# A change to a kernel

A Trainium2 kernel in raw Bass. Each change is traced through the code before it is run; then its result is given, and at the end why.

## The inputs

From the reference program:

~~~python
D_MODEL = 1024
BATCH = 1
SEQ = 512
DEPTH = 1
EPS = 1e-6
CHUNK = 128
SSD_INNER = D_MODEL
SSD_HEADDIM = 64
SSD_HEADS = SSD_INNER // SSD_HEADDIM
SSD_GROUPS = 2
SSD_STATE = 128
SSD_CONV = 4
SSD_CONV_DIM = SSD_INNER + 2 * SSD_GROUPS * SSD_STATE
LRU_WIDTH = D_MODEL
LRU_BLOCKS = 4
LRU_BLOCK = LRU_WIDTH // LRU_BLOCKS
LRU_CONV = 4
LRU_C = 8.0
RET_HEADS = 4
RET_QK_DIM = D_MODEL // (2 * RET_HEADS)
RET_V_DIM = D_MODEL // RET_HEADS
RET_WIDTH = RET_HEADS * RET_V_DIM
ROPE_BASE = 10000.0
FFN_DIM = 3 * D_MODEL
FFN_CONV = 3
N_BRANCHES = 3
IN_SPLITS = (SSD_INNER, SSD_CONV_DIM, SSD_HEADS, LRU_WIDTH, LRU_WIDTH,
             RET_HEADS * RET_QK_DIM, RET_HEADS * RET_QK_DIM, RET_WIDTH, RET_WIDTH,
             N_BRANCHES * D_MODEL)
IN_PROJ_DIM = sum(IN_SPLITS)
DEPTH_2 = 2
N_A_LAYERS = DEPTH_2 // 2
N_B_LAYERS = DEPTH_2 - N_A_LAYERS
D_FF = 2816
FFN_HALF = 0.5
MEM_TOKENS = 256
MEM_HEADS = 4
MEM_HEAD_DIM = 64
MEM_WIDTH = MEM_HEADS * MEM_HEAD_DIM
def setup_inputs(seed=0):
    out = dict(first_inputs(seed))
    for name, value in second_inputs(seed + 1).items():
        if name != "x":
            out[name + "_2"] = value
    return out
def setup_inputs(seed=0):
    import zlib
    import numpy as np
    out = dict(_drawn_inputs(seed))
    spreads = {}
    factors = {'ssd_conv_b': 2.708,
     'ssd_norm': 3.94,
     'lru_b_a': 8.0,
     'lru_b_i': 8.0,
     'norm_ffn': 2.726,
     'ffn_conv_b': 3.8,
     'mem_norm_g_2': 8.0,
     'g_mem_q_2': 8.0,
     'g_mem_k_2': 8.0,
     'g_q_lora_2': 8.0,
     'g_q_nope_2': 8.0,
     'g_q_rope_2': 8.0,
     'kv_norm_g_2': 8.0,
     'g_ckv_2': 8.0,
     'g_k_nope_2': 8.0,
     'g_k_rope_2': 8.0}
    for name, (base, spread) in spreads.items():
        noise = np.random.default_rng([zlib.crc32(name.encode()), seed]).standard_normal(out[name].shape)
        drawn = base * np.exp(spread * noise) if base else spread * noise
        out[name] = __import__('jax').numpy.asarray(drawn.astype(out[name].dtype))
    for name, factor in factors.items():
        out[name] = (out[name] * factor).astype(out[name].dtype)
    return out
~~~

## The kernel

This version passes the check below. Parts that the changes do not touch are left out, as marked.

~~~python
from contextlib import ExitStack
import numpy as np
import concourse.bass as bass
from concourse import mybir
F32 = mybir.dt.float32
F32R = mybir.dt.float32r
I32 = mybir.dt.int32
ALU = mybir.AluOpType
ACT = mybir.ActivationFunctionType
AX = mybir.AxisListType
P = 128
S = 512
D = 1024
DT = D // P
# ... lines 15 to 17 left out
RAW, HL = 4, 2
BANKS = 4
AUX = 4
SSD_HEADS, SSD_P, SSD_GROUPS = 16, 64, 2
XBC = 12
LRU_BLOCKS, LRU_C = 4, 8.0
RET_HEADS, RET_DK = 4, 128
# ... lines 25 to 30 left out
WIDTH = [S - P * c for c in range(CH)]
BANK_CHUNKS = [(5, (0,)), (6, (1, 3)), (7, (2,))]
OFF = [0, WIDTH[0], WIDTH[0] + WIDTH[1] + WIDTH[3], WIDTH[0] + WIDTH[1]]
CAUSAL = sum(WIDTH)
STAGES = [
    ("lru_x", 8, 8, 0), ("gate1", 8, 8, 0), ("lru", 12, 24, 8), ("xbc", 12, 12, 0), ("dt", 1, 1, 0),
    ("br1", 8, 8, 8), ("ssd_y", 8, 16, 8), ("z", 8, 8, 8), ("v", 8, 8, 0), ("br0", 8, 8, 8),
    ("qk", 8, 8, 0), ("g", 8, 8, 0), ("ret_y", 8, 16, 8), ("br2", 8, 8, 8),
# ... lines 39 to 43 left out
    ("mla_in", 5, 5, 0), ("ukv", 3, 12, 0), ("v_turned", 0, 6, 0), ("uq", 5, 9, 0), ("mem1", 4, 4, 0), ("wo1", 8, 8, 8),
    ("s1b_in", 44, 44, 22), ("s1b_out", 24, 8, 8),
]
class Stage:
    def __init__(self, n, t, s, panels, tiles, units):
        self.n, self.t, self.s, self.panels, self.tiles, self.units = n, t, s, panels, tiles, units
def schedule():
    out, n, t, s = {}, 0, 0, 0
    for name, panels, tiles, units in STAGES:
        out[name] = Stage(n, t, s, panels, tiles, units)
# ... lines 54 to 60 stand in the diff
    return any(a <= n <= b for a, b in POOL_RUNS.values())
def split_count(n):
    return sum(split_by_pool(m) == split_by_pool(n) for m in range(n + 1))
def split_runs():
    edges = sorted({0, PANELS, *(a for a, _ in POOL_RUNS.values()), *(b + 1 for _, b in POOL_RUNS.values())})
    return [(a, b - 1) for a, b in zip(edges, edges[1:])]
ROUNDS = [["k0", "k1"], ["k2", "k3"], ["k4", "k5"], ["mq0_1", "mq1_1"], ["q0", "q1"], ["q2", "q3"], ["q4", "q5"],
          ["qr0", "qr1"], ["mk0_1", "mk1_1"], ["qr2"]]
SMALL_NORMS = [(f"m{w}{j}_0", 1, MEM_D, c, False, (2, 3)) for w, c in (("k", MEM), ("q", S)) for j in range(2)]
SMALL_NORMS += [("ckv", 2, 2 * P, S, False, (0, 1, 2, 3)), ("krope", 1, 64, S, False, (0, 1, 2, 3)),
# ... lines 71 to 76 left out
def small_norms():
    out, squared, rotation = {}, {True: DT, False: 0}, 0
    for rooted, (name, tiles, dim, cols, by_scalar, slots) in enumerate(SMALL_NORMS):
        n = SmallNorm()
        n.tiles, n.dim, n.cols, n.by_scalar, n.heads = tiles, dim, cols, by_scalar, P // dim if dim < P else 1
# ... lines 82 to 84 left out
        first = 8 * (rooted % 8)
        n.stats = slice(first, first + n.heads * cols // P)
# ... lines 87 to 90 left out
VECS = [
    ("norm_mix", 8), ("ssd_conv_w", 48), ("ssd_conv_b", 12), ("ssd_dt_bias", 1), ("ssd_a_log", 1), ("ssd_d", 8),
    ("ssd_norm", 8), ("lru_conv_w", 32), ("lru_conv_b", 8), ("lru_b_a", 8), ("lru_b_i", 8), ("lru_lambda", 8),
# ... lines 94 to 98 left out
VCOL = {name: sum(n for _, n in VECS[:i]) for i, (name, _) in enumerate(VECS)}
NVEC = sum(n for _, n in VECS)
MATS = ["ident", "ones", "neg_upper", "neg_lower", "pair_turn", "half_turn", "ones64"]
def at(c, i, step):
    return c if i is None else i * step + c
def pick(buf, c, i, step):
    if i is None:
        return buf[:, c]
    return buf[:, bass.ds(i * step + c, 1)].rearrange("p a n -> p (a n)")
def col(vec, c, i, step):
    return vec[:, c:c + 1] if i is None else vec[:, bass.ds(i * step + c, 1)]
class Attention:
    def __init__(self, sems, heads, chunks, u0, t0, width, scale, pairs, probs, p_tok, scores, turned, outs, lag, stat,
# ... lines 112 to 114 left out
        self.heads, self.chunks, self.u0, self.t0, self.width, self.scale = heads, chunks, u0, t0, width, scale
# ... lines 116 to 121 left out
    def due(self, u, more):
        at_unit = [self.per_head * (hd + 1) + self.lag + more for hd in range(self.heads)]
        return [hd for hd, x in enumerate(at_unit) if x == u or u == self.n - 1 < x]
    def columns(self, u, which, e=None):
        c = self.stat + 4 * which + u * self.chunks % 4
        return slice(c, c + self.chunks) if e is None else slice(c + e, c + e + 1)
# ... lines 128 to 142 left out
def build(nc, A, out):
    with ExitStack() as ctx:
        def sb(stack, name, shape, dt=F32):
            return stack.enter_context(nc.sbuf_tensor(name, shape, dt))
        def sem(name):
            return ctx.enter_context(nc.semaphore(name))
# ... lines 149 to 151 left out
        h_hi = sb(ctx, "h_hi", [P, DT, S], F32R)
        h_lo = sb(ctx, "h_lo", [P, DT, S], F32R)
        x = sb(ctx, "x", [P, DT, S])
        stage = sb(ctx, "stage", [P, 2, S])
        tmp = sb(ctx, "tmp", [P, 4, S])
        cpad = sb(ctx, "cpad", [P, 2, S + 4])
        acc = sb(ctx, "acc", [P, S])
        rstd = sb(ctx, "rstd", [P, S])
        vec = sb(ctx, "vec", [P, NVEC])
# ... lines 161 to 163 left out
        small = sb(ctx, "small", [P, 164])
        mat = {name: mats[:, j] for j, name in enumerate(MATS)}
        with ExitStack() as one:
            with ExitStack() as r1:
                xb = sb(r1, "xb", [P, DT, S])
                xb_hi = sb(r1, "xb_hi", [P, DT, S], F32R)
                xb_lo = sb(r1, "xb_lo", [P, DT, S], F32R)
            with ExitStack() as r1:
                xbc = sb(r1, "xbc", [P, XBC, S])
# ... lines 173 to 185 left out
            with ExitStack() as r2:
                br_hi = sb(r2, "br_hi", [P, DT, S], F32R)
                br_lo = sb(r2, "br_lo", [P, DT, S], F32R)
                with ExitStack() as r3:
                    sg = sb(r3, "sg", [P, DT, S])
# ... lines 191 to 200 left out
            spare = sb(one, "spare", [P, 2, S])
# ... lines 202 to 229 left out
                    k_nope = sb(a, "k_nope", [P, MLA_HEADS, S])
                    v_mla = sb(a, "v_mla", [P, CH, MLA_HEADS * P])
                    with ExitStack() as b:
                        mem_x1 = sb(b, "mem_x1", [P, DT, MEM])
                    with ExitStack() as b:
                        q_rope = sb(b, "q_rope", [P, MLA_HEADS // 2, S])
                with ExitStack() as a:
                    mem_probs = sb(a, "mem_probs", [P, 2, S])
                    mem_p_tok = sb(a, "mem_p_tok", [P, 2, MEM // P, S])
        ps = ctx.enter_context(nc.psum_tensor("ps", [P, 8, S], F32))
# ... lines 240 to 245 stand in the diff
        mem_k1, mem_v1 = (spare[:, j].rearrange("p (a n) -> p a n", n=MEM) for j in range(2))
        mem_vt1 = rstd[:].rearrange("p (a n) -> p a n", n=MEM)
        cq_hi, cq_lo = h_hi[:, 0:3], h_lo[:, 0:3]
        H2 = F2 - DT
        h2_hi, h2_lo = mid_hi[:, H2:], mid_lo[:, H2:]
        class Joined:
            def __init__(self, first, last):
                self.first, self.last = first, last
            def __getitem__(self, at):
                return self.first[:, at[1]] if at[1] < H2 else self.last[:, at[1] - H2]
# ... lines 256 to 269 left out
        drained = sem("drained")
        posted = sem("posted")
        conv_done = sem("conv_done")
# ... lines 273 to 285 left out
        lru_gate = sem("lru_gate")
        lam_ready = sem("lam_ready")
# ... lines 288 to 315 left out
        mem_att = [
            Attention(mem_sems, MEM_HEADS, 2, 0, 0, all_keys, MEM_D ** -0.5, True, probs, p_tok, (ps[:, 5], ps[:, 6]),
                      (ps[:, 7],), (ps[:, 4],), 1, 80, lambda t: (cat_hi[:, CONV_T + t], cat_lo[:, CONV_T + t])),
            Attention(mem_sems, MEM_HEADS, 2, MEM_HEADS * CH // 2, MEM_HEADS // 2, all_keys, MEM_D ** -0.5, True, mem_probs,
                      mem_p_tok, (ps[:, 2], ps[:, 3]), (ps[:, 1],), (ps[:, 0],), 1, 80,
                      lambda t: (h_hi[:, MLA_HEADS + t], h_lo[:, MLA_HEADS + t]))]
# ... lines 322 to 324 left out
        mla_first = Attention(mla_sems, BESIDE, 1, 0, 0, causal_keys, QK_DIM ** -0.5, False, probs, p_tok,
                              (ps[:, 5], ps[:, 6]), (ps[:, 7],), (ps[:, 4],), 1, 144, lambda t: (h_hi[:, t], h_lo[:, t]))
        mla_rest = Attention(mla_sems, MLA_HEADS - BESIDE, 1, BESIDE * CH, BESIDE, causal_keys, QK_DIM ** -0.5, False, probs,
                             p_tok, (ps[:, 5], ps[:, 6], ps[:, 2], ps[:, 3]), (ps[:, 7], ps[:, 1]),
                             (ps[:, 0], ps[:, 4]), 2, 144, lambda t: (h_hi[:, BESIDE + t], h_lo[:, BESIDE + t]))
# ... lines 330 to 333 left out
        eps_col = small[:, 160:161]
        whole = [(5, 0), (6, 0), (7, 0), (6, WIDTH[1])]
        def bank(t):
            return ps[:, t % BANKS]
        def vcol(name, c, i=None, step=0):
            return col(vec, VCOL[name] + c, i, step)
        CV = {"lru_x": 0, "xbc": 8, "f1_in": 20}
# ... lines 341 to 369 left out
        def _(sp):
            wst = A["wstream"]
            sp.dma_start(vec[:, 0:DT], A["vec"][:, 0:DT]).then_inc(gain_loaded, 16)
# ... lines 373 to 378 left out
            sp.dma_start(vec[:, DT:], A["vec"][:, DT:]).then_inc(const_loaded, 16)
            for n in range(2, RAW):
                sp.dma_start(raw[:, n], wst[n]).then_inc(w_loaded[n], 16)
            def load(n, i=None):
                sp.wait_ge(lo_of(n), at(split_count(n), i, RAW))
                src = wst[n + RAW] if i is None else wst[bass.ds(i * RAW + (n + RAW), 1)].rearrange("a p n -> (a p) n")
                sp.dma_start(raw[:, n % RAW], src).then_inc(w_loaded[n % RAW], 16)
# ... lines 386 to 396 left out
        def _(pool):
# ... lines 398 to 410 left out
            pool.wait_ge(posted, ST["br0"].s + 8)
            pool.dma_start(rope_r[:], A["rope_r"]).then_inc(side_loaded, 16)
            pool.wait_ge(side_loaded, 16)
            pool.dma_start(tmp[:], A["ret_decay"]).then_inc(side_loaded, 16)
            pool.wait_ge(side_loaded, 32)
            split_run("retention")
            for c in range(DT):
                pool.wait_ge(posted, ST["br2"].s + c + 1)
# ... lines 419 to 437 left out
        def _(pe):
# ... lines 439 to 449 left out
            def bank_free(t, i=None, step=0):
                if t >= BANKS:
                    pe.wait_ge(drained, at(t - BANKS + 1, i, step))
# ... lines 453 to 468 left out
            def gemm(name, hi, lo, ready=None, ktiles=KB, groups=None, after_first=None, more=None,
                     between=None):
                st, parts = ST[name], -(-ktiles // KB)
                def body(i, o):
                    first = i is not None or o == 0
                    for b in range(4):
                        for part in range(parts):
                            start = first and b == 0
                            tile_part(st.n + (4 * o + b) * parts + part, st.t + 4 * o + b, hi, lo, part, parts, ktiles,
                                      i, 4 * parts, 4, ready if start else None, more=more if start else None,
                                      between=between if start else None)
                        if after_first and i is None and o == b == 0:
                            after_first()
                if groups is None:
                    repeat(pe, name, 4, body, peel=after_first is not None)
                for o in groups or ():
                    body(None, o)
            def h_tile(k):
                return hs[0] - DT + k + 1
            def norm_sum(ready, value, cols=S, tiles=DT):
# ... lines 489 to 491 left out
                nc.tensor.matmul(ps[:, AUX, 0:cols], ONES, acc[:, 0:cols], start=True, stop=True).then_inc(ss_done, 1)
                norms[0] += 1
                hs[0] += tiles
            def late_sum(two=False):
                late[0] += DT
                norm_sum(tile_squared, late[0], tiles=0)
                if two:
                    nc.tensor.matmul(ps[:, AUX + 1], ONES, spare[:, 0], start=True, stop=True).then_inc(ss_done, 1)
# ... lines 500 to 522 left out
            def spread_norms(*names):
                for name in names:
# ... lines 525 to 527 left out
                    for c in range(n.cols // P):
                        for head in range(n.heads):
                            rows = slice(P // n.heads * head, P // n.heads * (head + 1))
# ... lines 531 to 538 left out
            def memory_sum(value):
                pe.wait_ge(acc_ready, value)
                nc.tensor.matmul(aux_tile()[:, 0:MEM], ONES, acc[:, 0:MEM], start=True, stop=True).then_inc(aux_done, 1)
# ... lines 542 to 551 left out
            def att_start(a, score, tiles):
                pe.wait_ge(aux_used, aux[0])
                pe.wait_ge(rms_done, norms[0])
                pe.wait_ge(drained, tiles)
# ... lines 556 to 588 left out
            gemm("gate1", h_hi, h_lo, (h_ready, h_tile))
            st, conv0 = ST["lru"], 0
            pe.wait_ge(const_loaded, 32)
            for b in range(LRU_BLOCKS):
                n, t = st.n + 3 * b, st.t + 6 * b
                pe.wait_ge(lo_of(n), split_count(n))
                pe.wait_ge(conv_done, conv0 + 2 * b + 2)
# ... lines 596 to 643 left out
            for hd in range(SSD_HEADS):
# ... lines 645 to 647 left out
                t, rows = st.t + 2 * p, slice(SSD_P * (hd % 2), SSD_P * (hd % 2) + SSD_P)
# ... lines 649 to 662 left out
            gemm("br0", br_hi, br_lo, (h_ready, h_tile))
            gemm("qk", h_hi, h_lo)
            for j in range(DT):
                tile_part(ST["g"].n + j, ST["g"].t + j, h_hi, h_lo, 0, 1, KB)
                dst = aux_tile()
                pe.wait_ge(drained, ST["qk"].t + j + 1)
                nc.tensor.matmul(dst, mat["pair_turn"], qk[:, j], start=True, stop=True).then_inc(aux_done, 1)
                dst = aux_tile()
                pe.wait_ge(drained, ST["v"].t + j + 1)
# ... lines 672 to 711 left out
            def memory_turned(drained_to, v_in):
                for j in range(2):
                    pe.wait_ge(drained, drained_to - 1 + j)
# ... lines 715 to 768 left out
            gemm("s1a_in0", h_hi, h_lo, new_x("s0b_out"), after_first=late_sum)
# ... lines 770 to 773 left out
            gemm("s1a_in", h_hi, h_lo)
            gemm("s1a_out", mid_hi, mid_lo, (posted, lambda k: ST["s1a_in0"].s + k + 1), F2)
            st = ST["mla_in"]
            for j in range(5):
                tile_part(st.n + j, st.t + j, h_hi, h_lo, 0, 1, KB, ready=new_x("s1a_out") if j == 0 else None)
# ... lines 779 to 784 left out
            for g in range(3):
# ... lines 786 to 788 left out
                for m in range(4):
                    bank_free(t + m)
                    for k in range(2):
                        mm = three(bank(t + m), *blocks(n, 2 * m + k), lat_hi[:, k], lat_lo[:, k], k == 0, k == 1)
# ... lines 793 to 798 left out
            for hd in range(MLA_HEADS):
                t = ST["v_turned"].t + hd
                bank_free(t)
                pe.wait_ge(drained, ST["ukv"].t + 2 * hd + 2)
                for c in range(CH):
                    mm = nc.tensor.transpose(bank(t)[:, P * c:P * c + P], q_nope[:, hd, P * c:P * c + P], IDENT)
# ... lines 805 to 809 left out
            for g in range(5):
                n, t = st.n + g, st.t + 2 * g
                pe.wait_ge(lo_of(n), split_count(n))
                for m in range(min(2, st.tiles - 2 * g)):
                    bank_free(t + m)
                    for k in range(3):
                        mm = three(bank(t + m), *blocks(n, 3 * m + k), cq_hi[:, k], cq_lo[:, k], k == 0, k == 2)
# ... lines 817 to 821 left out
            for j in range(4):
                tile_part(ST["mem1"].n + j, ST["mem1"].t + j, mem1_hi, mem1_lo, 0, 1, KB, ready=(h_ready, h_tile), cols=MEM)
# ... lines 824 to 831 left out
            pe.wait_ge(drained, ST["wo1"].t)
# ... lines 833 to 838 left out
            def mla_score(dst, unit):
                hd, lc = unit // CH, unit % CH
                w, q = P * (lc + 1), slice(P * lc, P * lc + P)
# ... lines 842 to 864 left out
            gemm("wo1", h_hi, h_lo, (mla_rest.pv_taken, lambda k: min(max(k + 1, MLA_HEADS - 1), MLA_HEADS)),
                 more=(mem_att[1].pv_taken, lambda k: mem_att[1].t0 + k - MLA_HEADS + 1 if k >= MLA_HEADS else 0),
                 groups=(0, 1))
            ffn("s1b", new_x("wo1"), h=(h2_hi, h2_lo), mid=(Joined(mid_hi, h_hi), Joined(mid_lo, h_lo)))
        @block.scalar
        def _(act):
            norms, aux = [0], [0]
            def split(n, i=None, step=0):
                if n >= PANELS:
                    return
                r = n % RAW
                act.wait_ge(w_loaded[r], at(16 * (n // RAW + 1), i, 4 * step))
# ... lines 877 to 885 stand in the diff
                return stage[:, s % 2]
            def gemm(name, dst, func=ACT.Copy, parts=1, groups=None):
                st = ST[name]
                def body(i, o):
                    for b in range(4):
                        for part in range(parts):
                            n = st.n + (4 * o + b) * parts + part
                            split(n + 1, i, 4 * parts)
                        drain(n, st.t + 4 * o + b, dst(4 * o + b, i), i, 4 * parts, 4, func)
                if groups is None:
                    repeat(act, name, 4, body)
                for o in groups or ():
                    body(None, o)
            def to_stage(name):
                return lambda c, i: stage_slot(ST[name].s + c, i, 4)
            def to_pad(name):
                def room(c, i):
                    cv = CV[name] + c
                    if cv >= 2:
                        act.wait_ge(conv_done, at(cv - 1, i, 4))
                    return cpad[:, cv % 2, 4:]
                return room
            def root(dim=D, cols=S, dst=rstd):
                act.wait_ge(ss_done, norms[0] + 1)
                nc.scalar.activation(dst[:, 0:cols], ps[:, AUX, 0:cols], ACT.Sqrt, bias=eps_col, scale=1.0 / dim)\
                    .then_inc(rms_done, 1)
                norms[0] += 1
            def square(name, tile):
                n = NORM[name]
                nc.scalar.activation(tmp[:, n.slots[0], 0:n.cols], tile, ACT.Square).then_inc(act_squared, 1)
            def roots(*names):
                for name in names:
# ... lines 918 to 920 left out
                    nc.scalar.activation(small[:, n.stats], ps[:, AUX + (aux[0] - 1) % 4, 0:n.stats.stop - n.stats.start],
                                         ACT.Sqrt, bias=eps_col, scale=1.0 / n.dim).then_inc(small_rms, 1)
            def memory_root(r):
                aux[0] += 1
                act.wait_ge(aux_done, aux[0])
                nc.scalar.activation(r[:, 0:MEM], ps[:, AUX + (aux[0] - 1) % 4, 0:MEM], ACT.Sqrt, bias=eps_col,
                                     scale=1.0 / D).then_inc(mem_rms, 1)
            def att_copy(a, u):
                w, hd, q = a.width(u), u // a.per_head, P * a.chunks * (u % a.per_head)
                act.wait_ge(a.pt_done, a.u0 + u + 1)
                src = a.turned[u % len(a.turned)][:, 0:a.chunks * w]
                nc.scalar.activation(a.p_tok[:, hd % 2, 0:w // P, q:q + P * a.chunks],
                                     src.rearrange("p (c n) -> p c n", n=P * a.chunks), ACT.Copy).then_inc(a.pt_copied, 1)
            def att_unit(a, u):
# ... lines 935 to 938 left out
                for e in range(a.chunks):
                    ins = nc.scalar.activation(a.prob(u)[:, w * e:w * e + w], a.scores[u % a.ahead][:, w * e:w * e + w],
                                               ACT.Exp, bias=small[:, a.columns(u, 0, e)], scale=a.scale,
                                               accum_out=small[:, a.columns(u, 1, e)])
# ... lines 943 to 948 left out
            split(0)
            for k in range(DT):
                act.wait_ge(x_loaded[k], 16)
                nc.scalar.activation(x_squares[k], x[:, k], ACT.Square).then_inc(act_squared, 1)
            split(1)
            split(2)
            act.wait_ge(consts_ready, 1)
            root()
            nc.scalar.activation(small[0:16, 8:9], vcol("ssd_a_log", 0)[0:16], ACT.Exp).then_inc(sp_exp, 1)
            act.wait_ge(sp_in, 1)
# ... lines 959 to 966 stand in the diff
            for b in range(LRU_BLOCKS):
# ... lines 968 to 984 stand in the diff
                    drain(n + 1 + j, t + 4 + j, stage_slot(st.s + 2 * b + j), func=ACT.Gelu_apprx_tanh)
            st = ST["xbc"]
            pad_of = to_pad("xbc")
            def silu(c, i=None):
                act.wait_ge(conv_done, at(CV["xbc"] + c + 1, i, 4))
                tile = pick(xbc, c, i, 4)
                nc.scalar.activation(tile, tile, ACT.Silu).then_inc(act_done, 1)
            def xbc_body(i, o):
                for b in range(4):
                    c = 4 * o + b
                    split(st.n + c + 1, i, 4)
                    drain(st.n + c, st.t + c, pad_of(c, i), i, 4, 4)
                    if c >= 2:
                        silu(c - 2, i)
            repeat(act, "xbc", 4, xbc_body, peel=True)
# ... lines 1000 to 1003 left out
            drain(n, t, decay[0:16, 0, 0:S], func=ACT.Identity, rows=slice(0, 16), bias=vcol("ssd_dt_bias", 0)[0:16])
            act.wait_ge(sp_in, 2)
            nc.scalar.activation(decay[0:16, 0, S:2 * S], decay[0:16, 0, S:2 * S], ACT.Exp).then_inc(sp_exp, 1)
# ... lines 1007 to 1010 left out
            def pair_out(p):
                dst = stage_slot(st.s + p)
                act.wait_ge(y_done, 2 * p + 2)
                nc.scalar.activation(dst, bank(st.t + 2 * p), ACT.Copy).then_inc(drained, 1)
                drain(st.n + p, st.t + 2 * p + 1, sg[:, p])
            for hd in range(SSD_HEADS):
# ... lines 1017 to 1019 left out
                for b, cs in BANK_CHUNKS:
                    for c in cs:
                        o = OFF[c] - OFF[cs[0]]
                        ins = nc.scalar.activation(decay[:, hd % 2, OFF[c]:OFF[c] + WIDTH[c]], ps[:, b, o:o + WIDTH[c]],
                                                   ACT.Exp, bias=small[:, 80 + 16 * c + hd:81 + 16 * c + hd])
# ... lines 1025 to 1027 left out
                elif hd:
# ... lines 1029 to 1031 left out
            act.wait_ge(drained, st.t + st.tiles)
            for o in range(2):
                half = sg[:, 4 * o:4 * o + 4]
                if o == 0:
                    nc.scalar.activation(half, half, ACT.Sigmoid).then_inc(gate0_ready, 1)
                else:
                    root()
                gemm("v", lambda c, i: pick(sgl, c, i, 4), groups=[o])
                if o == 1:
                    nc.scalar.activation(half, half, ACT.Sigmoid).then_inc(gate0_ready, 1)
            gemm("br0", to_stage("br0"))
            gemm("qk", lambda c, i: pick(qk, c, i, 4))
            st = ST["g"]
            for j in range(DT):
# ... lines 1046 to 1048 left out
                drain(st.n + j, st.t + j, sgl[:, j], func=ACT.Silu)
            st = ST["ret_y"]
            for hd in range(RET_HEADS):
                split(st.n + 2 * hd + 1)
                for j in range(2):
# ... lines 1054 to 1056 left out
                    nc.scalar.activation(dst, bank(t), ACT.Copy).then_inc(drained, 1)
                for j in range(2):
                    k = 2 * hd + j
                    drain(st.n + k, st.t + 4 * hd + 2 + j, qk[:, hd + 4 * j], func=ACT.Sigmoid)
# ... lines 1061 to 1063 left out
            gemm("br2", to_stage("br2"))
            gemm("wo", to_stage("wo"))
            def gates(name, func, ready, first=None):
                st = ST[name]
                early = EARLY.get(name, 0)
                def body(i, o):
                    for pr in range(2):
# ... lines 1071 to 1077 left out
                        nc.scalar.activation(tmp[:, s % 2], tmp[:, s % 2], func).then_inc(act_done, 1)
                repeat(act, name, 4, body, peel=first is not None)
            gates("f1_in", ACT.Gelu_apprx_tanh,
                  lambda c, i: act.wait_ge(conv_done, at(CV["f1_in"] + c + 1, i, 2)), root)
            gemm("f1_out", to_stage("f1_out"), parts=3)
            def silus(name, first=None):
                gates(name, ACT.Silu, lambda c, i: act.wait_ge(drained, at(ST[name].t + 2 * c + 1, i, 4)), first)
# ... lines 1085 to 1087 left out
            def two_roots():
                act.wait_ge(ms_ready, 1)
                nc.scalar.activation(spare[:, 1], spare[:, 1], ACT.Sqrt).then_inc(rms_done, 1)
# ... lines 1091 to 1100 left out
            def memory(l, k, v_in, behind=None):
                st = ST[f"mem{l}"]
                for j in range(4):
                    split(st.n + j + 1)
                    if j == 0:
                        act.wait_ge(drained, st.t)
                    drain(st.n + j, st.t + j, k[:, j] if j < 2 else v_in[:, j - 2], cols=MEM)
# ... lines 1108 to 1136 left out
            for g in range(3):
                split(st.n + g + 1)
                if g == 0:
                    act.wait_ge(drained, st.t)
                for m in range(4):
                    hd = 2 * g + m // 2
                    drain(st.n + g, st.t + 4 * g + m, (q_nope if m % 2 else k_nope)[:, hd])
# ... lines 1144 to 1160 left out
            act.wait_ge(drained, st.t - MLA_HEADS)
            squares_of(0)
            for hd in range(MLA_HEADS):
                act.wait_ge(v_turned, hd + 1)
                nc.scalar.activation(v_mla[:, :, P * hd:P * hd + P],
                                     bank(ST["v_turned"].t + hd).rearrange("p (c n) -> p c n", n=P), ACT.Copy)\
                    .then_inc(drained, 1)
            squares_of(1)
            for g in range(5):
                if g:
                    split(st.n + g + 1)
                for m in range(min(2, st.tiles - 2 * g)):
# ... lines 1173 to 1175 left out
                    drain(st.n + g, st.t + k, q_nope[:, k] if k < MLA_HEADS else q_rope[:, k - MLA_HEADS])
                roots_of(g)
                if g == 2:
                    act.wait_ge(drained, st.t + 6)
                squares_of(g + 2)
            def behind(j):
                roots_of(5 + j)
                if j < 3:
                    act.wait_ge(drained, ST["mem1"].t + j + 1)
# ... lines 1185 to 1199 left out
        def _(dve):
# ... lines 1201 to 1203 left out
            def done(ins):
                steps.up(ins)
                dve.wait_ge(dve_step, steps.value())
            def split(n, i=None, step=0):
                if n >= PANELS or split_by_pool(n):
                    return
                dve.wait_ge(hi_ready, at(n + 1, i, step))
                v.tensor_tensor(w_lo[:, n % HL], raw[:, n % RAW], w_hi[:, n % HL].bitcast(F32), ALU.subtract)\
                    .then_inc(lo_ready, 1)
            def halves(hi, lo, src, sem=None):
                done(v.tensor_copy(hi, src))
                ins = v.tensor_tensor(lo, src, hi.bitcast(F32), ALU.subtract)
                if sem is None:
                    done(ins)
                else:
                    ins.then_inc(sem, 1)
            def drained_tile(t, i=None, step=0):
                dve.wait_ge(drained, at(t + 1, i, step))
# ... lines 1222 to 1235 left out
            def gemm(name, post, nsteps, parts=1, groups=None, before=None):
                st = ST[name]
                def body(i, o):
                    for b in range(4):
                        for part in range(parts):
                            split(st.n + (4 * o + b) * parts + part + 1, i, 4 * parts)
                        if post:
                            drained_tile(st.t + 4 * o + b, i, 4)
                            post(4 * o + b, i)
                        if before:
                            before(4 * o + b)
                if groups is None:
                    repeat(dve, name, 4, body, (steps, 4 * nsteps))
                for o in groups or ():
                    body(None, o)
# ... lines 1251 to 1264 left out
            def scaled(n, t, dst, i=None, step=0, scale=rstd[:]):
                dve.wait_ge(panel_done, at(n + 1, i, step))
                v.tensor_tensor(dst, bank(t), scale, ALU.mult).then_inc(drained, 1)
            def times_gain(hi, lo, src, gain, sem):
# ... lines 1269 to 1271 left out
            def normalise(src, gain, hi, lo, tiles=range(DT), cols=S, r=rstd):
                for k in tiles:
                    h = tmp[:, 2 + k % 2, 0:cols]
                    done(v.scalar_tensor_tensor(out=h, in0=src[:, k], scalar=gain(k), in1=r[:, 0:cols],
                                                op0=ALU.mult, op1=ALU.mult))
                    halves(hi[:, k], lo[:, k], h, h_ready)
            def convolve(dst, src, taps, weight, bias, c, i, step, final, first):
                w = [weight(k, c, i, step) for k in range(taps)]
                if bias is None:
                    done(v.tensor_scalar(dst, src[:, first:first + S], w[0], None, ALU.mult))
                else:
                    done(v.tensor_scalar(dst, src[:, first:first + S], w[0], bias(c, i, step), ALU.mult, ALU.add))
                for k in range(1, taps):
                    ins = v.scalar_tensor_tensor(out=dst, in0=src[:, first + k:first + k + S], scalar=w[k], in1=dst,
                                                 op0=ALU.mult, op1=ALU.add)
# ... lines 1287 to 1290 left out
            def log1p_twice(n, z, w):
                done(v.tensor_scalar(z, n, 2.0, None, ALU.add))
                done(v.reciprocal(z, z))
# ... lines 1294 to 1297 left out
                for k in range(7, 0, -1):
                    done(v.scalar_tensor_tensor(out=n, in0=n, scalar=coef[k], in1=w, op0=ALU.add, op1=ALU.mult))
                done(v.scalar_tensor_tensor(out=n, in0=n, scalar=1.0, in1=z, op0=ALU.add, op1=ALU.mult))
# ... lines 1301 to 1307 left out
            def squares(name, *tiles):
                n = NORM[name]
                for j, tile in enumerate(tiles):
                    v.tensor_tensor(tmp[:, n.slots[j], 0:n.cols], tile, tile, ALU.mult).then_inc(sq_ready, 1)
            def reciprocals(*names):
                for name in names:
# ... lines 1314 to 1316 left out
                    v.reciprocal(small[:, n.stats], small[:, n.stats]).then_inc(aux_used, 1)
            def small_norm(name, tiles, gains):
                r = aux_tile()[:, 0:NORM[name].cols]
# ... lines 1320 to 1324 left out
            def att_max(a, u):
                w = a.width(u)
                dve.wait_ge(a.scored, a.u0 + u + 1)
                done(v.tensor_reduce(small[:, a.columns(u, 3)], a.scores[u % a.ahead][:, 0:a.chunks * w].rearrange(
                    "p (e n) -> p e n", n=w), AX.X, ALU.max))
                v.tensor_scalar(small[:, a.columns(u, 0)], small[:, a.columns(u, 3)], -a.scale, None, ALU.mult)\
                    .then_inc(a.max_ready, 1)
            def att_out(a, tile):
                dve.wait_ge(a.pv_done, a.t0 + tile + 1)
                hi, lo = a.cat(tile)
                halves(hi, lo, a.outs[tile % len(a.outs)], a.pv_taken)
            def att_unit(a, u):
# ... lines 1337 to 1340 left out
                done(v.reciprocal(small[:, a.columns(u, 2)], small[:, a.columns(u, 1)]))
                for e in range(a.chunks):
                    prob = a.prob(u)[:, w * e:w * e + w]
                    ins = v.tensor_scalar(prob, prob, small[:, a.columns(u, 2, e)], None, ALU.mult)
# ... lines 1345 to 1351 left out
            def residual(scale, name, gain, base=None, to=(h_hi, h_lo), old=None):
                st = ST[name]
                def post(c, i):
                    src = stage[:, (st.s + c) % 2]
                    xt = pick(x, c, i, 4)
# ... lines 1357 to 1360 left out
                    ins = v.scalar_tensor_tensor(out=xt, in0=src, scalar=scale, in1=xt if base is None else base[:, c],
                                                 op0=ALU.mult, op1=ALU.add)
# ... lines 1363 to 1366 left out
                    times_gain(pick(to[0], c, i, 4), pick(to[1], c, i, 4), xt, gain(c, i), posted)
                    square_sum(xt, tile_squared)
                return post
            v.memset(cpad[:, :, 0:4], 0.0)
# ... lines 1371 to 1373 left out
            for k in range(DT):
                dve.wait_ge(x_loaded[k], 16)
                times_gain(u_hi[:, k], u_lo[:, k], x[:, k], vcol("norm_mix", k), u_ready)
            split(1)
            dve.wait_ge(ones_loaded, 16)
            dve.wait_ge(const_loaded, 32)
            v.tensor_copy(ident_r[:], mat["ident"])
            v.tensor_copy(neg_r[:, 0], mat["neg_upper"])
            v.tensor_copy(neg_r[:, 1], mat["neg_lower"]).then_inc(consts_ready, 1)
            lam, neg, z, w = (small[:, o:o + 8] for o in (16, 24, 32, 40))
            done(v.tensor_scalar(lam, vec[:, VCOL["lru_lambda"]:VCOL["lru_lambda"] + 8], -1.0, None, ALU.mult))
            minus_abs(neg, lam)
# ... lines 1386 to 1439 stand in the diff
                         lambda c, i, s: vcol("ssd_conv_b", c, i, s), c, i, 4, conv_done, 1)
            gemm("xbc", ssd_in, 3)
            split(ST["dt"].n + 1)
            raw_dt, neg = decay[0:16, 0, 0:S], decay[0:16, 0, S:2 * S]
            drained_tile(ST["dt"].t)
            minus_abs(neg, raw_dt)
            dve.wait_ge(sp_exp, 3)
            log1p_twice(neg, decay[0:16, 1, 0:S], decay[0:16, 1, S:2 * S])
            done(v.scalar_tensor_tensor(out=dt_rows[:, 0], in0=raw_dt, scalar=0.0, in1=neg, op0=ALU.max, op1=ALU.add))
            done(v.tensor_scalar(dt_rows[:, 1], dt_rows[:, 0], small[0:16, 9:10], None, ALU.mult))
            def first_branch(c, i):
                v.tensor_tensor(pick(x, c, i, 4), pick(sg, c, i, 4), stage[:, (ST["br1"].s + c) % 2], ALU.mult)\
                    .then_inc(posted, 1)
            gemm("br1", first_branch, 0)
            for g in range(SSD_GROUPS):
                for cs in ((0,), (1, 3), (2,)):
                    src, o = aux_tile(), 0
                    for c in cs:
                        ins = v.tensor_copy(cb[:, g, OFF[c]:OFF[c] + WIDTH[c]], src[:, o:o + WIDTH[c]])
                        o += WIDTH[c]
                    ins.then_inc(aux_used, 1)
            for c in range(CH):
                rows = slice(OFF[c], OFF[c] + WIDTH[c])
                done(v.tensor_tensor_scan(acs[:, rows], ONES[0:16, 0:1].to_broadcast([16, WIDTH[c]]),
                                          dt_rows[:, 1, P * c:S], 0.0, ALU.mult, ALU.add))
            halves(acs_hi[:], acs_lo[:], acs[:], acs_ready)
            for j in range(DT):
                src = aux_tile()
                v.tensor_copy(xs_tok[:, :, P * j:P * j + P], src.rearrange("p (c n) -> p c n", n=P)).then_inc(aux_used, 1)
            src = aux_tile()
            done(v.tensor_copy(small[:, 16:80], src[:, 0:64]))
            v.tensor_scalar(small[:, 80:144], src[:, 64:128], -1.0, None, ALU.mult).then_inc(aux_used, 1)
            st = ST["ssd_y"]
            def pair_in(p):
                drained_tile(st.t + 2 * p)
                v.scalar_tensor_tensor(out=xbc[:, p], in0=xbc[:, p], scalar=vcol("ssd_d", p), in1=stage[:, (st.s + p) % 2],
                                       op0=ALU.mult, op1=ALU.add).then_inc(posted, 1)
            for hd in range(SSD_HEADS):
                dve.wait_ge(decay_done, 3 * hd + 3)
                g = hd * SSD_GROUPS // SSD_HEADS
                for c in range(CH):
                    rows = slice(OFF[c], OFF[c] + WIDTH[c])
                    ins = v.scalar_tensor_tensor(out=decay[:, hd % 2, rows], in0=decay[:, hd % 2, rows],
                                                 scalar=small[:, 16 + 16 * c + hd:17 + 16 * c + hd], in1=cb[:, g, rows],
# ... lines 1484 to 1489 left out
            def gate_z(c, i):
                y = pick(xbc, c, i, 4)
                done(v.tensor_tensor(y, y, stage[:, (ST["z"].s + c) % 2], ALU.mult))
                square_sum(y, posted)
            def next_branch(name, split_out=False, gate=lambda c, i: pick(sg, c, i, 4)):
                def post(c, i):
                    part, m = tmp[:, 2 + c % 2], pick(x, c, i, 4)
                    done(v.tensor_tensor(part, gate(c, i), stage[:, (ST[name].s + c) % 2], ALU.mult))
                    ins = v.tensor_tensor(m, m, part, ALU.add)
                    if split_out:
                        done(ins)
                        halves(pick(mg_hi, c, i, 4), pick(mg_lo, c, i, 4), m, posted)
# ... lines 1502 to 1507 left out
            gemm("v", None, 0, groups=[1], before=lambda c: normalise(
                xbc, lambda k: vcol("ssd_norm", k), br_hi, br_lo, range(2 * (c - 4), 2 * (c - 4) + 2)))
            dve.wait_ge(gate0_ready, 2)
            gemm("br0", next_branch("br0"), 1)
            gemm("qk", None, 0)
            dve.wait_ge(side_loaded, 32)
            for j in range(DT):
                split(ST["g"].n + j + 1)
                turned = aux_tile()
                scale = 1.0 if j < RET_HEADS else RET_DK ** -0.5
                q = qk[:, j]
                done(v.scalar_tensor_tensor(out=turned, in0=turned, scalar=scale, in1=rope_r[:, 1], op0=ALU.mult, op1=ALU.mult))
                done(v.scalar_tensor_tensor(out=q, in0=q, scalar=scale, in1=rope_r[:, 0], op0=ALU.mult, op1=ALU.mult))
                v.tensor_tensor(q, q, turned, ALU.add).then_inc(aux_used, 1)
                src = aux_tile()
                v.tensor_copy(v_tok[:, :, P * j:P * j + P], src.rearrange("p (c n) -> p c n", n=P)).then_inc(aux_used, 1)
            st = ST["ret_y"]
            def mask(hd):
# ... lines 1526 to 1528 left out
                for c in range(CH):
                    b, o = whole[c]
                    ins = v.tensor_tensor(scores[:, hd % 2, OFF[c]:OFF[c] + WIDTH[c]], ps[:, b, o:o + WIDTH[c]],
                                          tmp[:, hd, 0:WIDTH[c]], ALU.mult)
                ins.then_inc(ret_masked, 1)
            mask(0)
            for hd in range(RET_HEADS):
# ... lines 1536 to 1538 left out
                for j in range(2):
                    k = 2 * hd + j
                    drained_tile(st.t + 4 * hd + j)
                    square_sum(stage[:, (st.s + k) % 2], acc_ready if j else None, scratch=spare[:, 0])
# ... lines 1543 to 1545 left out
                for j in range(2):
                    k = 2 * hd + j
                    y = spare[:, j]
                    done(v.tensor_tensor(y, stage[:, (st.s + k) % 2], rstd[:], ALU.mult))
                    done(v.tensor_tensor(y, y, sgl[:, k], ALU.mult))
                    halves(br_hi[:, k], br_lo[:, k], y, posted)
            gemm("br2", next_branch("br2", True, lambda c, i: qk[:, c // 2 + 4 * (c % 2)]), 3, groups=(0, 1))
            clear_acc()
            x_gemm("wo", residual(1.0, "wo", lambda c, i: vcol("norm_ffn", c, i, 4), x_in), 3, groups=(0, 1))
# ... lines 1555 to 1587 left out
            def unnormed(c, i):
# ... lines 1589 to 1594 left out
                v.tensor_tensor(spare[:, 0], spare[:, 0], z, ALU.add).then_inc(tile_squared, 1)
# ... lines 1596 to 1631 left out
            def memory_rms(r):
                aux[0] += 1
                dve.wait_ge(mem_rms, 1 if r is not rstd else 2)
                v.reciprocal(r[:, 0:MEM], r[:, 0:MEM]).then_inc(aux_used, 1)
# ... lines 1636 to 1642 left out
            def memory_values(v_by_token):
                for j in range(2):
                    src = aux_tile()
                    v.tensor_copy(v_by_token[:, :, P * j:P * j + P],
                                  src[:, 0:MEM].rearrange("p (c n) -> p c n", n=P)).then_inc(aux_used, 1)
# ... lines 1648 to 1750 left out
            def turn(tile):
# ... lines 1752 to 1754 left out
                v.tensor_tensor(tile, tile, turned, ALU.add).then_inc(aux_used, 1)
# ... lines 1756 to 1914 left out
~~~

## The check

Each version is built for the chip and then run in the instruction-level simulator with its race detector on. The run must end, and the outputs must be finite and agree with the reference within bounds. A version can fail by a data race, a semaphore race, a deadlock, NaN or inf, wrong values, a read of memory that it has not written, or a refusal by the build. The simulator fills memory that was never written with NaN and refuses most reads of bytes that still belong to an earlier tile. The race detector takes semaphore waits and drains, with what follows from them, as order. Queue order serves between TensorE's matmuls and transposes, except in the row-tile case below; on another engine it does not order a compute instruction's write after an earlier compute instruction's read, whatever the distance. It also counts as data races, when nothing orders them, two engines on one PSUM bank and 32-partition quadrant, reads included; two matmuls from different row tiles of one tiling mode into one bank and quadrant; and two Pool instructions in which different Q7 cores both read or both write the same 16 partitions, the cores being counted from each operand's start partition. A wait on an engine's compute instruction covers its earlier compute instructions. Most reads of SBUF or PSUM bytes last written under another tensor's name are refused, padding included.

## Change 1, to the kernel above

~~~diff
--- before.py
+++ after.py
@@ -54,7 +54,7 @@
         n, t, s = n + panels, t + tiles, s + units
     return out, n
 ST, PANELS = schedule()
-POOL_RUNS = {"first": (3, ST["br0"].n), "retention": (ST["g"].n + 1, ST["br2"].n),
+POOL_RUNS = {"first": (ST["xbc"].n, ST["br0"].n), "retention": (ST["g"].n + 1, ST["br2"].n),
              "conv": (ST["conv0"].n + 2, ST["wo0"].n), "s1a": (ST["s1a_in0"].n + 2, ST["s1a_in"].n - 1),
              "mla": (ST["mla_in"].n + 2, ST["wo1"].n)}
 def split_by_pool(n):
@@ -240,6 +240,7 @@
         mem1_squares = [buf[:, j, MEM * e:MEM * e + MEM]
                         for buf in (stage, cpad[:, :, 4:]) for j in range(2) for e in range(2)]
         u_hi, u_lo = br_hi, br_lo
+        half_rate, neg_rate, half_bias = small[:, 0:8], small[:, 64:72], (small[:, 48:56], small[:, 56:64])
         x_squares = [tmp[:, k] for k in range(4)] + [stage[:, k] for k in range(2)] + [acc[:], spare[:, 0]]
         by_token = lambda ap: ap.rearrange("p a (b n) -> p (a b) n", n=MEM)
         mem1_hi, mem1_lo = by_token(h_hi[:, 4:8]), by_token(h_lo[:, 4:8])
@@ -877,9 +878,9 @@
                 if n >= HL:
                     act.wait_ge(panel_done, at(n - HL + 1, i, step))
                 nc.scalar.activation(w_hi[:, n % HL], raw[:, r], ACT.Copy).then_inc(hi_ready, 1)
-            def drain(n, t, dst, i=None, step=0, tstep=0, func=ACT.Copy, rows=slice(0, P), cols=S, bias=0.0):
+            def drain(n, t, dst, i=None, step=0, tstep=0, func=ACT.Copy, rows=slice(0, P), cols=S, bias=0.0, scale=1.0):
                 act.wait_ge(panel_done, at(n + 1, i, step))
-                nc.scalar.activation(dst, bank(t)[rows, 0:cols], func, bias=bias).then_inc(drained, 1)
+                nc.scalar.activation(dst, bank(t)[rows, 0:cols], func, bias=bias, scale=scale).then_inc(drained, 1)
             def stage_slot(s, i=None, step=0):
                 if s >= 2:
                     act.wait_ge(posted, at(s - 1, i, step))
@@ -959,8 +960,12 @@
             nc.scalar.activation(small[:, 24:32], small[:, 24:32], ACT.Exp).then_inc(sp_exp, 1)
             for n in range(2, ST["lru_x"].panels):
                 split(n + 1)
-            act.wait_ge(drained, ST["gate1"].t)
-            gemm("gate1", lambda c, i: pick(sg, c, i, 4), ACT.Sigmoid)
+            st = ST["gate1"]
+            for j in range(DT):
+                split(st.n + j + 1)
+                if j == 0:
+                    act.wait_ge(drained, st.t)
+                drain(st.n + j, st.t + j, sg[:, j], func=ACT.Sigmoid)
             st = ST["lru"]
             act.wait_ge(conv_done, DT)
             act.wait_ge(lam_ready, 1)
@@ -968,17 +973,20 @@
                 n, t = st.n + 3 * b, st.t + 6 * b
                 split(n + 1)
                 for m in range(2):
+                    j = 2 * b + m
                     if b:
                         act.wait_ge(posted, st.s + 2 * b - 1 + m)
-                    for g, name in enumerate(("lru_b_a", "lru_b_i")):
-                        drain(n, t + 2 * m + g, tmp[:, m + 2 * g], func=ACT.Sigmoid, bias=vcol(name, 2 * b + m))
+                    for g in range(2):
+                        drain(n, t + 2 * m + g, tmp[:, m + 2 * g], func=ACT.Tanh, bias=half_bias[g][:, j:j + 1], scale=0.5)
                     act.wait_ge(drained, t + 2 * m + 1)
-                    nc.scalar.activation(tmp[:, m], tmp[:, m], ACT.Tanh, scale=small[:, 2 * b + m:2 * b + m + 1])\
-                        .then_inc(lru_gate, 1)
+                    nc.scalar.activation((acc, rstd)[m][:], tmp[:, m], ACT.Exp, bias=neg_rate[:, j:j + 1],
+                                         scale=neg_rate[:, j:j + 1])
+                    nc.scalar.activation(tmp[:, m], tmp[:, m], ACT.Tanh, bias=half_rate[:, j:j + 1],
+                                         scale=half_rate[:, j:j + 1]).then_inc(lru_gate, 1)
                 split(n + 2)
                 for m in range(2):
                     act.wait_ge(lru_gate, 4 * b + m + 1)
-                    nc.scalar.activation(spare[:, m], tmp[:, m], ACT.Sqrt).then_inc(lru_gate, 1)
+                    nc.scalar.activation(spare[:, m], tmp[:, m], ACT.Sqrt, scale=0.25).then_inc(lru_gate, 1)
                 for j in range(2):
                     if j:
                         split(n + 3)
@@ -1386,54 +1394,77 @@
             split(2)
             reciprocal_root()
             st = ST["lru_x"]
-            drained_to = [acc[:], cpad[:, 0, 4:], cpad[:, 1, 4:], stage[:, 0], stage[:, 1]]
-            def lru_in(c):
-                src, dst = drained_to[c % 5], xb[:, c]
+            drained_to = [acc[:], cpad[:, 0, 4:], cpad[:, 1, 4:], stage[:, 0], stage[:, 1], spare[:, 0], spare[:, 1], tmp[:, 0]]
+            def lru_taps(c):
+                src, dst = drained_to[c], xb[:, c]
                 w = [vcol("lru_conv_w", 8 * k + c) for k in range(4)]
                 done(v.tensor_scalar(dst, src, w[3], vcol("lru_conv_b", c), ALU.mult, ALU.add))
                 for back in range(1, 4):
                     later = dst[:, back:]
                     done(v.scalar_tensor_tensor(out=later, in0=src[:, 0:S - back], scalar=w[3 - back], in1=later,
                                                 op0=ALU.mult, op1=ALU.add))
-                halves(xb_hi[:, c], xb_lo[:, c], dst, conv_done)
+            def lru_halves(c):
+                halves(xb_hi[:, c], xb_lo[:, c], xb[:, c], conv_done)
+            def mix_tile(k):
+                normalise(x, lambda k: vcol("norm_mix", k), h_hi, h_lo, (k,))
             for c in range(DT):
-                if c > 1:
-                    split(st.n + c + 1)
-                scaled(st.n + c, st.t + c, drained_to[c % 5])
+                scaled(st.n + c, st.t + c, drained_to[c])
                 if c < 4:
-                    normalise(x, lambda k: vcol("norm_mix", k), h_hi, h_lo, (2 * c, 2 * c + 1))
+                    mix_tile(2 * c)
+                elif c > 4:
+                    lru_halves(c - 5)
+                if c:
+                    split(st.n + c + 2)
+                if c < 4:
+                    mix_tile(2 * c + 1)
                 else:
-                    lru_in(c - 4)
-            for c in range(4, DT):
-                lru_in(c)
+                    dve.wait_ge(drained, st.t + c - 3)
+                    lru_taps(c - 4)
+            st = ST["gate1"]
+            for j in range(DT):
+                if j < 5:
+                    lru_halves(3 + j)
+                if j < DT - 1:
+                    split(st.n + j + 2)
+                if j < 4:
+                    dve.wait_ge(drained, ST["lru_x"].t + 5 + j)
+                    lru_taps(4 + j)
             dve.wait_ge(sp_exp, 2)
             log1p_twice(neg, z, w)
             done(v.scalar_tensor_tensor(out=neg, in0=lam, scalar=0.0, in1=neg, op0=ALU.max, op1=ALU.add))
-            v.tensor_scalar(small[:, 0:8], neg, LRU_C / 2, None, ALU.mult).then_inc(lam_ready, 1)
+            for g, name in enumerate(("lru_b_a", "lru_b_i")):
+                v.tensor_scalar(half_bias[g], vec[:, VCOL[name]:VCOL[name] + 8], 0.5, None, ALU.mult)
+            v.tensor_scalar(half_rate, neg, LRU_C / 4, None, ALU.mult)
+            v.tensor_scalar(neg_rate, neg, -LRU_C / 2, None, ALU.mult).then_inc(lam_ready, 1)
             done(v.tensor_scalar(small[0:16, 9:10], small[0:16, 8:9], -1.0, None, ALU.mult))
-            gemm("gate1", None, 0)
             st = ST["lru"]
             for b in range(LRU_BLOCKS):
                 n, t = st.n + 3 * b, st.t + 6 * b
-                split(n + 1)
-                split(n + 2)
+                if b == 0:
+                    split(n + 1)
+                for m in range(2):
+                    j = 2 * b + m
+                    u = tmp[:, 2 + m]
+                    dve.wait_ge(lru_gate, 4 * b + 1 + m)
+                    v.scalar_tensor_tensor(out=u, in0=u, scalar=1.0, in1=xb[:, j], op0=ALU.add, op1=ALU.mult)
+                    if m == 0:
+                        split(n + 2)
                 for m in range(2):
                     j = 2 * b + m
                     q, u, root_t = (acc, rstd)[m][:], tmp[:, 2 + m], spare[:, m]
-                    dve.wait_ge(lru_gate, 4 * b + 1 + m)
-                    done(v.tensor_tensor(u, u, xb[:, j], ALU.mult))
-                    done(v.tensor_scalar(q, tmp[:, m], 1.0, None, ALU.add))
-                    done(v.reciprocal(q, q))
                     dve.wait_ge(lru_gate, 4 * b + 3 + m)
-                    done(v.scalar_tensor_tensor(out=root_t, in0=root_t, scalar=2.0, in1=q, op0=ALU.mult, op1=ALU.mult))
+                    done(v.scalar_tensor_tensor(out=root_t, in0=q, scalar=1.0, in1=root_t, op0=ALU.add, op1=ALU.mult))
                     done(v.tensor_tensor(u, u, root_t, ALU.mult))
-                    done(v.tensor_scalar(q, q, 2.0, -1.0, ALU.mult, ALU.add))
+                    done(v.scalar_tensor_tensor(out=q, in0=q, scalar=1.0, in1=tmp[:, m], op0=ALU.add, op1=ALU.mult))
+                    done(v.tensor_scalar(q, q, -1.0, 1.0, ALU.mult, ALU.add))
+                    if m == 0:
+                        split(n + 3)
                     done(v.tensor_tensor_scan(root_t, q, u, 0.0, ALU.mult, ALU.add))
                     drained_tile(t + 4 + m)
                     done(v.tensor_tensor(root_t, root_t, stage[:, (st.s + j) % 2], ALU.mult))
                     halves(br_hi[:, j], br_lo[:, j], root_t, posted)
-                    if m == 0:
-                        split(n + 3)
+                if b + 1 < LRU_BLOCKS:
+                    split(n + 4)
             def ssd_in(c, i):
                 convolve(pick(xbc, c, i, 4), cpad[:, (CV["xbc"] + c) % 2], 4,
                          lambda k, c, i, s: vcol("ssd_conv_w", XBC * k + c, i, s),
~~~

### Trace

1. The hunks in order.
   - `POOL_RUNS["first"]` now starts at `ST["xbc"].n` instead of 3.
   - New names `half_rate` (small 0:8), `neg_rate` (64:72) and `half_bias` (48:56, 56:64).
   - `drain` gains `scale`.
   - ScalarE: the gate1 `gemm` call is written out as a loop over `j`. The lru gates use Tanh, a new Exp goes into `acc`/`rstd`, the second Tanh takes a bias, and Sqrt takes scale 0.25.
   - VectorE: `drained_to` grows to 8 buffers. Taps and halves are separated, and splits move into the lru_x, gate1 and lru loops.
   - VectorE: new lru arithmetic without a reciprocal.

2. Panel numbers. By `STAGES`, lru_x is panels 0–7, gate1 8–15, lru 16–27, and xbc starts at 28. Are panels 3–27, formerly Pool's, all split by VectorE exactly once and in order?
   - Splits 0–2 are outside the new loops; `split(1)` and `split(2)` are printed.
   - lru_x: c=1 gives `split(3)`, c=4 gives 6, c=7 gives 9.
   - gate1: j=0 gives 10, j=6 gives 16.
   - lru b=0 (n=16): 17, 18, 19, then 20. b=1 (n=19): 21, 22, 23. b=2: 24, 25, 26. b=3 (n=25): 27 and 28, and 28 returns early as Pool's.

   The sequence is complete. Pool's own loop is left out; its start follows the table.

3. Could these splits deadlock? `split(c + 2)` needs ScalarE's hi of panel c+2, which waits `panel_done` at c+1. VectorE has already waited that value in `scaled`. At gate1 j=0, `split(10)` needs panel 8 done. Panel 8 needs lo 8 (split at c=6) and the h tiles, all normalised by c=3. Its bank needs drained 5, already reached.

   In lru b=0, `split(18)` follows lru_gate 1. ScalarE issues hi 18 after both Tanhs, which need only panel 16. `split(19)` needs ScalarE's j=1 hi, behind the panel 17 drain, whose `stage_slot` waits only for older tiles. The closing `split(20)` pairs with ScalarE's first split of b=1, which needs panel 18. No cycle appears in the printed waits.

4. Do the new lru_x destinations collide? `scaled` writes `spare` and `tmp[:, 0]` for c=5,6,7. `mix_tile` uses only tmp slots 2 and 3, and those calls end at c=3. `lru_taps(7)` runs at gate1 j=3 with `done` on each read. ScalarE's first lru write to tmp waits `conv_done` DT and `lam_ready`, both behind these reads. Each taps call waits drained: c=4 waits t+1, and j=3 waits 8. Halves follow their taps: taps(3) at c=7 and halves(3) at gate1 j=0; taps(7) at j=3 and halves(7) at j=4. This closes.

5. Do the small columns overlap? `lam, neg, z, w` occupy 16:48; the new ranges are 0:8, 48:64 and 64:72. Columns 8 and 9 belong to the ssd scalars. The four writers read `neg` after a `done`, or `vec` after const_loaded 32. ScalarE waits `lam_ready` on the last of them, and a wait on a compute instruction covers the earlier compute instructions on that engine. The writes precede the first gate drain.

6. Is the arithmetic equivalent? With h = tanh(0.5(a+b)), the gate is r = (1+h)/2.
   - half_rate is 2·sp, so t = tanh(2·sp·(h+1)) = tanh(4·sp·r), as before.
   - neg_rate is −4·sp, so q = exp(−8·sp·r), the decay itself.
   - Since 1/(1+t) = (1+q)/2, the old root 2·sqrt(t)/(1+t) is sqrt(t)·(1+q). The new one is half of that, and u carries a factor 2 from (h+1).
   - The final q is 1 − (1+q)·t = 1 − (1−q) = q.

   Values agree; the argument of Sqrt stays non-negative.

7. Do `acc` and `rstd` conflict as Exp targets? For b=0, their last VectorE readers (`lru_taps(0)`, `scaled`) precede `lam_ready`. For b=1, m=0, ScalarE waits posted ≥ st.s+1, tile 0 finished, which covers its scan and its `tmp[:, m]` read; m=1 waits st.s+2 for `rstd`. VectorE reads q after lru_gate, whose increment on the Tanh covers the earlier Exp. Cross-engine order holds.

8. The ScalarE neighbours of the added Exp:
   `act.wait_ge(drained, t + 2 * m + 1)`
   `nc.scalar.activation((acc, rstd)[m][:], tmp[:, m], ACT.Exp, ...)` with no increment,
   `nc.scalar.activation(tmp[:, m], tmp[:, m], ACT.Tanh, ...).then_inc(lru_gate, 1)`.

   The drained wait orders Exp's read after the gate drain: for b=0, m=0, drained reaches t+1. Next, Tanh writes `tmp[:, 0]` in place while Exp has that same slot as input. What orders Tanh's write after Exp's read? No wait stands between them, and Exp raises nothing that could be waited on. The drained wait precedes both. The later lru_gate wait comes after Tanh and orders only Sqrt.

   The Trainium skill's PSUM page calls the ScalarE queue strict FIFO, but its Vector engine page warns that same-engine dependences need a semaphore. The stated check gives queue order no force here: outside TensorE it does not order a write after an earlier read. The old code had one reader, the in-place Tanh itself, so no such pair existed. The pair recurs for m=1 and in every block: eight times.

9. Is there a similar pair on VectorE? The u update `scalar_tensor_tensor(out=u, in0=u, ...)` has no `done`. The `done` on the root_t instruction comes before u is read again and covers it. In-place q updates each have `done`. Sqrt writes `spare` after VectorE's previous use, through posted for b > 0 and through `conv_done` DT and `lam_ready` for b=0. These close.

10. Weighing: build legality looks sound, since per-partition [P, 1] scale and bias are ordinary ScalarE operands, and values and progress hold on the printed lines. The Exp read of `tmp[:, m]` followed at once by the Tanh write of the same bytes is unordered on every schedule, first in block 0. The forecast is a data race reported on `tmp` between those two activations.

Verdict before the run: it fails with a data race (chance of passing: 7 in 100).

### Result

The version passed the check. It also gave the right result on a Trainium2 chip.

## Why change 1 passed

A near version deadlocked:

~~~text
DeadlockException: Deadlock detected!
simulate(): machine quiescent with 18 timeline(s) still parked — deadlock:
  core 0 I-11766: parked on SemWait { wait: SyncWait { sync_type: semaphore, id: 148, ant_name: Some("lam_ready"), wait_mode: sem_ge_imm, wait_value: Some(1), wait_reg: None }, receive_overhead_ns: 4 }
  core 0 I-1295: parked on SemWait { wait: SyncWait { sync_type: semaphore, id: 128, ant_name: Some("lo_ready"), wait_mode: sem_ge_imm, wait_value: Some(18), wait_reg: None }, receive_overhead_ns: 12 }
[cut]
~~~

From that version to this one:

~~~diff
--- before.py
+++ after.py
@@ -1425,5 +1425,6 @@
                 if j < 5:
                     lru_halves(3 + j)
-                split(st.n + j + 2)
+                if j < DT - 1:
+                    split(st.n + j + 2)
                 if j < 4:
                     dve.wait_ge(drained, ST["lru_x"].t + 5 + j)
@@ -1440,7 +1441,9 @@
             for b in range(LRU_BLOCKS):
                 n, t = st.n + 3 * b, st.t + 6 * b
+                if b == 0:
+                    split(n + 1)
                 for m in range(2):
                     j = 2 * b + m
-                    q, u = (acc, rstd)[m][:], tmp[:, 2 + m]
+                    u = tmp[:, 2 + m]
                     dve.wait_ge(lru_gate, 4 * b + 1 + m)
                     v.scalar_tensor_tensor(out=u, in0=u, scalar=1.0, in1=xb[:, j], op0=ALU.add, op1=ALU.mult)
~~~

The place where the near version broke is the split of panel 17, the second panel of `lru` (gate1 is panels 8–15, lru starts at 16).

ScalarE writes its high half only after `act.wait_ge(lam_ready, 1)`, in the first `split(n + 1)` of the lru loop. VectorE increments `lam_ready` only after its gate1 loop, with the `neg_rate` write. VectorE's split must first meet `dve.wait_ge(hi_ready, at(n + 1, i, step))`, which is 18 for panel 17, so it must follow that write.

Here `if j < DT - 1:` stops the gate1 loop at panel 16, and `if b == 0: split(n + 1)` takes panel 17 in the lru loop. The near version had no such guard: j = 7 asked for 8 + 7 + 2 = 17 before `lam_ready`.

Its message shows one wait on `lam_ready` for 1, likely ScalarE, and one on `lo_ready` for 18, likely TensorE wanting panel 17. VectorE's wait on `hi_ready` is not in the printed part. The cycle is ScalarE on `lam_ready` and VectorE on `hi_ready`. The deciding rule is the code's: an engine's queue blocks at its wait, so a later increment on it cannot come.

The sums also hold: half the old root times twice the old gate.

The trace in hindsight. Step 8 went wrong. It took the in-place `ACT.Tanh` on `tmp[:, m]` after the un-incremented `ACT.Exp` read as a race, which step 10 repeated as unordered on every schedule, from the check's sentence on queue order. No wait stands between the two, as it said, yet the run reported nothing. The result does not say what the detector took as order there, and that disagreement stays open.

The skill support was also stretched. The Vector engine page's measured hazard is a same-engine read after a write; this pair is a write after a read of the same tile, on an engine whose queue the PSUM page calls strict FIFO. That did not justify a chance of passing of 7 in 100. Whether FIFO alone protects the pair on every chip run is not settled by one right result.

Step 3 reached the right conclusion on progress but never tested `lam_ready`, the edge that the near version closed into a cycle. The printed order of `act.wait_ge(lam_ready, 1)`, ScalarE's `split(n + 1)` and VectorE's increment would have shown it. The counts in steps 2 and 3 hold.

To carry over. When panel splits are moved earlier on one engine, check that the other engine's half of each split does not sit behind a semaphore which the first engine raises only later. A stale-read warning for a read after a write is not evidence about a write after a read.
